# A change to a kernel

A Trainium2 kernel in Tile. Each change is traced through the code before it is run; then its result is given, and at the end why.

## The inputs

From the reference program:

~~~python
D_MODEL = 2048
BATCH = 1
SEQ = 256
DEPTH = 1
GDN_HEADS = 16
GDN_HEAD_K = 128
GDN_HEAD_V = 128
GDN_CONV = 4
GDN_CHUNK = 64
QK_W = GDN_HEADS * GDN_HEAD_K
V_W = GDN_HEADS * GDN_HEAD_V
SC_WIDTH = 2048
SC_CONV = 3
D_FF = -(-8 * D_MODEL // (3 * 256)) * 256
EPS = 1e-6
IN_SIZES = (QK_W, QK_W, V_W, V_W, GDN_HEADS, GDN_HEADS, SC_WIDTH, SC_WIDTH, SC_WIDTH, D_MODEL, D_MODEL)
IN_WIDTH = sum(IN_SIZES)
kernel_name = "hybrid_gdn_shortconv_gated_merge"
_drawn_inputs = setup_inputs
def setup_inputs(seed: int = 0) -> dict:
    key = jax.random.key(seed)
    ks = jax.random.split(key, 17)
    L = DEPTH
    nrm = lambda k, shape, fan_in: jax.random.normal(k, shape, jnp.float32) * (fan_in ** -0.5)
    gain = lambda k, shape: 1.0 + 0.02 * jax.random.normal(k, shape, jnp.float32)
    return {
        "x": jax.random.normal(ks[0], (BATCH, SEQ, D_MODEL), jnp.float32),
        "ln_mix_g": gain(ks[1], (L, D_MODEL)),
        "w_in": nrm(ks[2], (L, D_MODEL, IN_WIDTH), D_MODEL),
        "conv_qkv_w": nrm(ks[3], (L, GDN_CONV, 2 * QK_W + V_W), GDN_CONV),
        "A_log": jnp.log(jax.random.uniform(ks[4], (L, GDN_HEADS), jnp.float32, 1.0, 16.0)),
        "dt_bias": 0.1 * jax.random.normal(ks[5], (L, GDN_HEADS), jnp.float32),
        "gdn_norm_g": gain(ks[6], (L, GDN_HEAD_V)),
        "w_proj_a": nrm(ks[7], (L, V_W, D_MODEL), V_W),
        "conv_sc_w": nrm(ks[8], (L, SC_CONV, SC_WIDTH), SC_CONV),
        "w_proj_b": nrm(ks[9], (L, SC_WIDTH, D_MODEL), SC_WIDTH),
        "w_out": nrm(ks[10], (L, D_MODEL, D_MODEL), D_MODEL),
        "ln_ffn_g": gain(ks[11], (L, D_MODEL)),
        "w_gate": nrm(ks[12], (L, D_MODEL, D_FF), D_MODEL),
        "w_up": nrm(ks[13], (L, D_MODEL, D_FF), D_MODEL),
        "w_down": nrm(ks[14], (L, D_FF, D_MODEL), D_FF),
        "ln_final_g": gain(ks[15], (D_MODEL,)),
    }
def setup_inputs(seed=0):
    import zlib
    import numpy as np
    out = dict(_drawn_inputs(seed))
    spreads = {}
    factors = {'dt_bias': 8.0, 'gdn_norm_g': 8.0, 'ln_ffn_g': 4.446, 'ln_final_g': 2.748}
    for name, (base, spread) in spreads.items():
        noise = np.random.default_rng([zlib.crc32(name.encode()), seed]).standard_normal(out[name].shape)
        drawn = base * np.exp(spread * noise) if base else spread * noise
        out[name] = __import__('jax').numpy.asarray(drawn.astype(out[name].dtype))
    for name, factor in factors.items():
        out[name] = (out[name] * factor).astype(out[name].dtype)
    return out
~~~

## The kernel

This version passes the check below. Parts that the changes do not touch are left out, as marked.

~~~python
import math
from contextlib import ExitStack
import concourse.bass as bass
import concourse.tile as tile
from concourse import mybir
from concourse.masks import make_identity
from concourse._compat import with_exitstack
F32 = mybir.dt.float32
F32R = mybir.dt.float32r
AF = mybir.ActivationFunctionType
ALU = mybir.AluOpType
P = 128
T = 256
D = 2048
KD = D // P
H = 16
HG = 4
NG = H // HG
DFF = 5632
KF = DFF // P
W = 512
EPS = 1e-6
KGRP = 2
AHEAD = 2
# ... lines 25 to 30 stand in the diff
    tc: tile.TileContext,
    x: bass.AP,
    xT: bass.AP,
    w_in: bass.AP,
    w_ba: bass.AP,
    w_pa: bass.AP,
    w_pb: bass.AP,
    w_out: bass.AP,
    w_gate: bass.AP,
    w_up: bass.AP,
    w_down: bass.AP,
    ln_mix: bass.AP,
    ln_ffn: bass.AP,
    ln_fin: bass.AP,
    cqkv: bass.AP,
    csc: bass.AP,
    a_log: bass.AP,
    dt_bias: bass.AP,
    norm_g: bass.AP,
# ... lines 50 to 55 stand in the diff
    SC0 = 4 * NG
    GT0 = SC0 + 3 * NS
    ctx.enter_context(
        tc.manual_schedule(engines={ENG.PE, ENG.Activation, ENG.DVE, ENG.Pool, ENG.SP})
    )
    const = ctx.enter_context(tc.tile_pool(name="const", bufs=1))
    wpool = ctx.enter_context(tc.tile_pool(name="wpool", bufs=2))
    apool = ctx.enter_context(tc.tile_pool(name="apool", bufs=1))
    io = ctx.enter_context(tc.tile_pool(name="io", bufs=2))
    small = ctx.enter_context(tc.tile_pool(name="small", bufs=2))
# ... lines 66 to 69 left out
    def bank(nm):
        return ps_sm.tile([P, 512], F32, tag="sm", name=nm)
    def pair(pool, tag, nm):
        return tuple(
            pool.tile([P, HG, T], F32R, tag=f"{tag}{e}", name=f"{nm}{e}") for e in "hl"
        )
    order = []
    for g in range(NG):
        order += [(w_in[4 * g + i], KD) for i in range(4)]
    order += [(w_in[SC0 + i], KD) for i in range(3 * NS)]
    for br, wp in enumerate((w_pb, w_pa)):
        for n in range(NS):
            order += [(w_in[GT0 + br * NS + n], KD), (wp[n], KD)]
    order += [(w_out[n], KD) for n in range(NS)]
    for n in range(NF):
# ... lines 85 to 91 stand in the diff
            n = nxt[0]
            src, k0 = groups[n]
            raw = wpool.tile([P, KGRP, W], F32, tag="raw", name=f"raw{n}", bufs=4)
# ... lines 95 to 126 stand in the diff
                for m in range(2):
# ... lines 128 to 138 stand in the diff
    nc.sync.dma_start(g_mix, ln_mix)
    ident = const.tile([P, P], F32, name="ident")
    make_identity(nc, ident)
    ones = const.tile([P, P], F32, name="ones")
    nc.gpsimd.memset(ones, 1.0)
    upper = const.tile([P, P], F32, name="upper")
    lower = const.tile([P, P], F32, name="lower")
    nc.gpsimd.affine_select(
# ... lines 147 to 149 left out
    nc.gpsimd.affine_select(
        out=lower, in_=ones, pattern=[[-1, P]], compare_op=ALU.is_gt, fill=0.0,
# ... lines 152 to 155 left out
    def block_rows(dst, src, e, lo, hi):
        nb = P // e
        nc.gpsimd.affine_select(
            out=dst, in_=src, pattern=[[-e, nb], [0, e]], compare_op=ALU.is_ge,
            fill=0.0, base=-lo, channel_multiplier=1,
        )
        nc.gpsimd.affine_select(
            out=dst, in_=dst, pattern=[[e, nb], [0, e]], compare_op=ALU.is_gt,
            fill=0.0, base=hi, channel_multiplier=-1,
        )
    block_rows(
        dmask.rearrange("p (m e) -> p m e", e=BS), ones.rearrange("p (m e) -> p m e", e=BS), BS, 0, BS
# ... lines 168 to 176 left out
    nc.vector.tensor_reduce(
        out=par[:, 1:2], in_=lmask[:, 0, :], op=ALU.add, axis=mybir.AxisListType.X
    )
    nc.vector.tensor_scalar(
        out=par[:, 0:1], in0=par[:, 1:2], scalar1=-1.0 / BS, scalar2=None, op0=ALU.mult
    )
    nc.vector.tensor_scalar(
        out=par[:, 1:2], in0=par[:, 0:1], scalar1=-1.0, scalar2=-1.0, op0=ALU.mult, op1=ALU.add
    )
    lower_r = const.tile([P, P], F32R, name="lower_r")
    nc.vector.tensor_copy(lower_r, lower)
    ones_r = const.tile([P, P], F32R, name="ones_r")
    nc.vector.tensor_copy(ones_r, ones)
    g_ffn = const.tile([P, KD], F32, name="g_ffn")
    wc = const.tile([P, 3 * H, 4], F32, name="wc")
    wsc = const.tile([P, KD, 3], F32, name="wsc")
    alog = const.tile([P, H], F32, name="alog")
    dtb = const.tile([P, H], F32, name="dtb")
# ... lines 195 to 218 stand in the diff
    def rows_tile(nm):
        return io.tile([P, 2, W], F32, tag="rows", name=nm)
    def chan_tile(nm):
        return io.tile([P, HG, T], F32, tag="cv", name=nm)
# ... lines 223 to 243 stand in the diff
    xg = [pair(apool, f"a{n}", f"xg{n}") for n in range(NS)]
    oa = [pair(apool, f"s{n}", f"oa{n}") for n in range(NS)]
    ob = [pair(apool, f"s{NS + n}", f"ob{n}") for n in range(2)]
    pg = ExitStack()
    gp = pg.enter_context(tc.tile_pool(name="gp", bufs=1))
    wba = gp.tile([P, KD, 2 * H], F32, tag="R", name="wba")
    pba = ps_tc.tile([P, 512], F32, tag="tc", name="pba")
    pbv = [
# ... lines 252 to 281 stand in the diff
    gdec_r = const.tile([P, 2, 2, H], F32R, name="gdec_r")
    aj = const.tile([P, H], F32, name="aj")
    def scalars():
        for m in range(2):
            xm = gp.tile([P, D], F32, tag=("kq", "ua")[m], name=f"xm{m}")
            nc.sync.dma_start(xm, x[:, m, :])
            if m == 0:
# ... lines 289 to 334 stand in the diff
        kq, ss = st["kq", g], st["ss", g]
        rows = rows_tile(f"rows_{nm}")
        evac_rows(pt, rows)
# ... lines 338 to 375 stand in the diff
    def post_v(g, pt):
        nm = f"v{g}"
        rows = rows_tile(f"rows_{nm}")
# ... lines 379 to 430 stand in the diff
                )
# ... lines 432 to 523 stand in the diff
            )
        yield
        M = gp.tile(shp, F32, tag="M", name=f"M_{g}")
        Z = gp.tile(shp, F32, tag="Z", name=f"Z_{g}")
        def each(nm, f, done):
            for cp in range(2):
                b = bank(f"{nm}_{g}_{cp}")
                bv = b.rearrange("p (c i n) -> p c i n", c=2, i=2)
                for c in range(2):
                    for i in range(2):
                        f(bv[:, c, i, :], 2 * cp + c, i)
# ... lines 535 to 554 stand in the diff
            yield
        v = st["v", g]
        u = gp.tile([P, 2, HG, P], F32, tag="M", name=f"u_{g}")
        w = gp.tile([P, HG, P], F32, tag="c32", name=f"w_{g}")
        def quad(nm, f):
            b = bank(nm)
            bv = b.rearrange("p (c n) -> p c n", n=P)
            for c in range(HG):
                f(bv[:, c, :], c)
# ... lines 564 to 584 stand in the diff
        zs = st["z", g]
        ssq = small.tile([P, 2, HG], F32, tag="so", name=f"so_{g}")
        ov = gp.tile([P, 2, HG, P], F32, tag="Z", name=f"ov_{g}")
# ... lines 588 to 633 stand in the diff
        evac_rows(pc, rows)
        yield
        ph_ = None
        while ("h", n) not in st:
# ... lines 638 to 644 stand in the diff
        yield
        y = chan_tile(f"sy{n}")
        st["y", n] = y
        for hp in range(2):
            ch = to_channels(rows, f"sc{n}", hp)
            for j in range(2):
                c = 2 * hp + j
                conv(ch[:, j, :], lambda i: wsc[:, HG * n + c, i:i + 1], 3, y[:, c, :])
            yield
    def post_b(n, pt):
        rows = rows_tile(f"scb{n}")
        evac_rows(pt, rows)
        yield
        y = st["y", n]
        for hp in range(2):
# ... lines 660 to 666 stand in the diff
    for n in range(NS):
        if n == 2:
            drain(last)
# ... lines 670 to 676 stand in the diff
        st["h", n] = product(xg, KD, f"sch{n}")
        pt = product(xg, KD, f"scb{n}")
        lastb = spawn(post_b(n, pt))
    mg = [
        lp.tile([P, 2, W], F32, tag=f"s{2 * NS + n // 2}{'hl'[n % 2]}", name=f"mg{n}") for n in range(NS)
    ]
    mm_ = []
    def post_m(n):
        yield
        hi, lo = mm_[n]
        for hp in range(2):
            ch = to_channels(mg[n], f"m{n}", hp)
            sl = slice(2 * hp, 2 * hp + 2)
            split(hi[:, sl, :], lo[:, sl, :], ch)
            yield
    for br, src in enumerate((ob, oa)):
        for n in range(NS):
            pt = product(xg, KD, f"gate{br}{n}")
            sg = rows_tile(f"sg_{br}_{n}")
            evac_rows(pt, sg, AF.Sigmoid)
            if br == 0 and n == 0:
                drain(lastb)
# ... lines 699 to 708 stand in the diff
    hg = [pair(apool, f"a{n}", f"hg{n}") for n in range(NS)]
    ssh = const.tile([P, 2, NS], F32, name="ssh")
    rh = const.tile([P, 2], F32, name="rh")
    def post_h(n):
# ... lines 713 to 719 stand in the diff
            for j in range(2):
                c = 2 * hp + j
                split(
                    hg[n][0][:, c, :], hg[n][1][:, c, :], ch[:, j, :],
                    scale=g_ffn[:, HG * n + c:HG * n + c + 1],
                )
# ... lines 726 to 739 stand in the diff
        yield
        hi, lo = ff[n]
        for hp in range(2):
            ch = to_channels(sg, f"ff{n}", hp)
            sl = slice(2 * hp, 2 * hp + 2)
            split(hi[:, sl, :], lo[:, sl, :], ch)
            yield
    for n in range(NF):
        pt = product(hg, KD, f"fg{n}")
        if n == 0:
# ... lines 750 to 759 stand in the diff
        ff.append(pair(apool if n < NS + 2 else lp, f"s{n}", f"ff{n}"))
# ... lines 761 to 791 stand in the diff
    KT = w.shape[0] // P
    return np.ascontiguousarray(
        np.stack([w[:, c:c + W].reshape(KT, P, W).transpose(1, 0, 2) for c in cols])
    )
def kernel(**inputs):
    import numpy as np
    import concourse.bacc as _bacc
    from concourse.bass_utils import run_bass_kernel_spmd as _run
# ... lines 800 to 802 left out
    q0, k0, v0, z0, ba0 = 0, D, 2 * D, 3 * D, 4 * D
    b0 = ba0 + 2 * H
    c0, h0, ga0, gb0 = b0 + D, b0 + 2 * D, b0 + 3 * D, b0 + 4 * D
    cols = []
    for g in range(NG):
        cols += [k0 + g * W, q0 + g * W, v0 + g * W, z0 + g * W]
    for n in range(D // W):
        cols += [c0 + n * W, h0 + n * W, b0 + n * W]
    for n in range(D // W):
        cols.append(gb0 + n * W)
    for n in range(D // W):
        cols.append(ga0 + n * W)
    dc = [n * W for n in range(D // W)]
    fc = [n * W for n in range(DFF // W)]
    arrays_l = [
        ("x", np.ascontiguousarray(x.reshape(2, P, D).transpose(1, 0, 2))),
        ("xT", np.ascontiguousarray(x.T.reshape(KD, P, T).transpose(1, 0, 2))),
        ("w_in", _chunks(w_in, cols)),
        ("w_ba", np.ascontiguousarray(w_in[:, ba0:ba0 + 2 * H].reshape(KD, P, 2 * H).transpose(1, 0, 2))),
# ... lines 822 to 827 left out
        ("ln_mix", np.ascontiguousarray(a["ln_mix_g"][0].reshape(KD, P).T)),
        ("ln_ffn", np.ascontiguousarray(a["ln_ffn_g"][0].reshape(KD, P).T)),
        ("ln_fin", np.ascontiguousarray(np.broadcast_to(a["ln_final_g"], (P, D)))),
# ... lines 831 to 838 left out
    for name, arr in arrays_l:
        arrays[f"in_{name}_dram"] = arr
        args.append(
            nc.dram_tensor(f"in_{name}_dram", arr.shape, mybir.dt.from_np(arr.dtype), kind="ExternalInput").ap()
        )
    args.append(nc.dram_tensor("out_0_dram", (P, 2, D), F32, kind="ExternalOutput").ap())
# ... lines 845 to 849 left out
~~~

## The check

Each version is built for the chip and then run in the instruction-level simulator with its race detector on. The run must end, and the outputs must be finite and agree with the reference within bounds. A version can fail by a data race, a semaphore race, a deadlock, NaN or inf, wrong values, a read of memory that it has not written, or a refusal by the build. The simulator fills memory that was never written with NaN and refuses most reads of bytes that still belong to an earlier tile. Tile gives a tile its slot at its first write; tiles of one tag take their slots in the order in which the code first writes them, while other ready work may be reordered; a deadlock over slots is found when the kernel is built.

## Change 1, to the kernel above

~~~diff
--- before.py
+++ after.py
@@ -25,6 +25,39 @@
 BS = 16
 LEVELS = (16, 32, 64)
 ENG = mybir.EngineType
+class Pace:
+    RATE = {"act": (200.0, 0.84), "dve": (70.0, 1.04), "pool": (100.0, 2.3)}
+    def __init__(self):
+        self.t = {"pe": 0.0, "act": 0.0, "dve": 0.0, "pool": 0.0}
+        self.chain = None
+    def spend(self, eng, ns):
+        start = self.t[eng] if self.chain is None else max(self.t[eng], self.chain)
+        self.t[eng] = start + ns
+        if self.chain is not None:
+            self.chain = self.t[eng]
+class Lane:
+    def __init__(self, pace, eng, key):
+        self.pace, self.eng, self.key = pace, eng, key
+    def __getattr__(self, name):
+        f = getattr(self.eng, name)
+        def call(*a, **k):
+            out = k["out"] if "out" in k else a[0]
+            n = math.prod(out.shape[1:])
+            if name == "dma_start":
+                if self.pace.chain is not None:
+                    self.pace.chain += 2800.0
+            elif self.key == "pe":
+                one = name == "transpose"
+                rhs = None if one else (k["rhs"] if "rhs" in k else a[2])
+                cyc = 2 * n if one else n if rhs.dtype == F32R else 4 * n
+                self.pace.spend("pe", max(60, cyc) / 2.4 + 3.0)
+            else:
+                if name == "tensor_reduce":
+                    n = math.prod((k["in_"] if "in_" in k else a[1]).shape[1:])
+                fixed, rate = Pace.RATE[self.key]
+                self.pace.spend(self.key, fixed + rate * n)
+            return f(*a, **k)
+        return call
 @with_exitstack
 def tile_gdn_shortconv_layer(
     ctx: ExitStack,
@@ -50,6 +83,11 @@
     out: bass.AP,
 ):
     nc = tc.nc
+    pace = Pace()
+    pe = Lane(pace, nc.tensor, "pe")
+    act = Lane(pace, nc.scalar, "act")
+    dve = Lane(pace, nc.vector, "dve")
+    pool = Lane(pace, nc.gpsimd, "pool")
     PS = bass.MemoryType.PSUM
     NS = D // W
     NF = DFF // W
@@ -85,7 +123,7 @@
         order += [(w_gate[n], KD), (w_up[n], KD)]
     order += [(w_down[n], KF) for n in range(NS)]
     groups = [(src, k0) for src, KT in order for k0 in range(0, KT, KGRP)]
-    ready = {}
+    ready, freed = {}, {}
     nxt = [0, 0]
     def ensure(i):
         while nxt[0] <= min(i, len(groups) - 1):
@@ -95,32 +133,39 @@
             nc.sync.dma_start(raw, src[:, k0:k0 + KGRP, :])
             wh = wpool.tile([P, KGRP, W], F32R, tag="wh", name=f"wh{n}", bufs=AHEAD + 1)
             wl = wpool.tile([P, KGRP, W], F32R, tag="wl", name=f"wl{n}", bufs=AHEAD + 1)
-            nc.scalar.copy(wh, raw)
-            nc.vector.tensor_tensor(wl, raw, wh, op=ALU.subtract)
-            ready[n] = (wh, wl)
+            chain, pace.chain = pace.chain, freed.get(n - AHEAD - 1, 0.0)
+            act.copy(wh, raw)
+            dve.tensor_tensor(wl, raw, wh, op=ALU.subtract)
+            ready[n] = (wh, wl, pace.chain)
+            pace.chain = chain
             nxt[0] += 1
     tasks = []
-    def step():
+    def step(force=False):
         for t in list(tasks):
+            if not force and t[1] > pace.t["pe"]:
+                continue
+            pace.chain = t[1]
             try:
-                next(t)
+                next(t[0])
+                t[1] = pace.chain
             except StopIteration:
                 tasks.remove(t)
+            pace.chain = None
     def drain(t):
         while t in tasks:
-            step()
-    def spawn(t):
+            step(True)
+    def spawn(gen):
+        t = [gen, pace.t["pe"]]
         tasks.append(t)
         return t
-    def product(stat, KT, nm, before=None):
+    def product(stat, KT, nm, after=None):
         pt = [ps_mm.tile([P, W], F32, tag="mm", name=f"mm{m}_{nm}") for m in range(2)]
         for k0 in range(0, KT, KGRP):
-            if before is not None:
-                before(k0)
             i = nxt[1]
             nxt[1] += 1
             ensure(i)
-            wh, wl = ready.pop(i)
+            wh, wl, at = ready.pop(i)
+            pace.t["pe"] = max(pace.t["pe"], at)
             for j in range(KGRP):
                 k = k0 + j
                 hi, lo = stat[k // HG]
@@ -128,11 +173,14 @@
                     sl = slice(m * P, (m + 1) * P)
                     trio = ((hi, wh), (lo, wh), (hi, wl))
                     for e, (a, w) in enumerate(trio):
-                        nc.tensor.matmul(
+                        pe.matmul(
                             pt[m], a[:, k % HG, sl], w[:, j, :],
                             start=(k == 0 and e == 0), stop=(k == KT - 1 and e == 2),
                         )
-            ensure(i + AHEAD + (before is None))
+            freed[i] = pace.t["pe"]
+            if after is not None:
+                after(k0 // KGRP)
+            ensure(i + AHEAD + 1)
             step()
         return pt
     g_mix = const.tile([P, KD], F32, name="g_mix")
@@ -195,24 +243,24 @@
     ng = const.tile([P, P], F32, name="ng")
     def split(hi, lo, src, scale=None):
         if scale is None:
-            nc.scalar.copy(hi, src)
-            nc.vector.tensor_tensor(lo, src, hi, op=ALU.subtract)
+            act.copy(hi, src)
+            dve.tensor_tensor(lo, src, hi, op=ALU.subtract)
         else:
-            nc.scalar.activation(hi, src, AF.Copy, scale=scale)
-            nc.vector.scalar_tensor_tensor(
+            act.activation(hi, src, AF.Copy, scale=scale)
+            dve.scalar_tensor_tensor(
                 out=lo, in0=src, scalar=scale, in1=hi, op0=ALU.mult, op1=ALU.subtract
             )
     def rsqrt(v, n, nm, scale):
         t = small.tile([P, n], F32, tag=f"rs_t{n}", name=f"rst_{nm}")
-        nc.vector.tensor_scalar(out=t, in0=v, scalar1=scale, scalar2=EPS, op0=ALU.mult, op1=ALU.add)
+        dve.tensor_scalar(out=t, in0=v, scalar1=scale, scalar2=EPS, op0=ALU.mult, op1=ALU.add)
         y = small.tile([P, n], F32, tag=f"rs_y{n}", name=f"rsy_{nm}")
-        nc.scalar.activation(y, t, AF.Ln)
-        nc.scalar.activation(y, y, AF.Exp, scale=-0.5)
+        act.activation(y, t, AF.Ln)
+        act.activation(y, y, AF.Exp, scale=-0.5)
         u = small.tile([P, n], F32, tag=f"rs_u{n}", name=f"rsu_{nm}")
-        nc.vector.tensor_tensor(u, y, y, op=ALU.mult)
-        nc.vector.tensor_tensor(u, u, t, op=ALU.mult)
-        nc.vector.tensor_scalar(out=u, in0=u, scalar1=-0.5, scalar2=1.5, op0=ALU.mult, op1=ALU.add)
-        nc.vector.tensor_tensor(y, y, u, op=ALU.mult)
+        dve.tensor_tensor(u, y, y, op=ALU.mult)
+        dve.tensor_tensor(u, u, t, op=ALU.mult)
+        dve.tensor_scalar(out=u, in0=u, scalar1=-0.5, scalar2=1.5, op0=ALU.mult, op1=ALU.add)
+        dve.tensor_tensor(y, y, u, op=ALU.mult)
         return y, t
     def bc(ap, n):
         return ap.unsqueeze(2).broadcast_to([P, ap.shape[1], n])
@@ -223,21 +271,21 @@
     rx = const.tile([P, 2], F32, name="rx")
     def evac_rows(pt, dst, func=AF.Copy):
         for m in range(2):
-            nc.scalar.activation(dst[:, m, :], pt[m], func, scale=rx[:, m:m + 1])
+            act.activation(dst[:, m, :], pt[m], func, scale=rx[:, m:m + 1])
     def to_channels(rows, nm, hp):
         b = ps_tc.tile([P, 512], F32, tag="tc", name=f"tc_{nm}_{hp}")
         bv = b.rearrange("p (h t) -> p h t", t=T)
         for j in range(2):
             c = 2 * hp + j
             for m in range(2):
-                nc.tensor.transpose(
+                pe.transpose(
                     bv[:, j, m * P:(m + 1) * P], rows[:, m, c * P:(c + 1) * P], ident
                 )
         return bv
     def conv(src, wt, taps, y):
-        nc.vector.tensor_scalar(out=y, in0=src, scalar1=wt(taps - 1), scalar2=None, op0=ALU.mult)
+        act.activation(y, src, AF.Copy, scale=wt(taps - 1))
         for s in range(1, taps):
-            nc.vector.scalar_tensor_tensor(
+            dve.scalar_tensor_tensor(
                 out=y[:, s:], in0=src[:, :T - s], scalar=wt(taps - 1 - s), in1=y[:, s:],
                 op0=ALU.mult, op1=ALU.add,
             )
@@ -252,30 +300,34 @@
         pba[:, 0:2 * H],
         ps_tc.tile([P, 512], F32, tag="tc", name="pbb")[:, 0:2 * H],
     ]
-    def load_x(k0):
-        if k0 % HG:
+    xqs = []
+    def load_x(n):
+        xt = io.tile([P, HG, T], F32, tag="rows", name=f"xt{n}")
+        nc.sync.dma_start(xt, xT[:, n * HG:n * HG + HG, :])
+        xq = chan_tile(f"xq{n}")
+        xqs.append(xq)
+        hi, lo = xg[n]
+        dve.tensor_tensor(xq, xt, bc(g_mix[:, n * HG:n * HG + HG], T), op=ALU.mult)
+        dve.tensor_copy(hi, xq)
+        dve.tensor_tensor(lo, xq, hi, op=ALU.subtract)
+    def after_first(i):
+        if i % 2 == 0:
             return
-        n = k0 // HG
-        xt = io.tile([P, HG, T], F32, tag="rows", name=f"xt{n}")
-        nc.sync.dma_start(xt, xT[:, k0:k0 + HG, :])
-        if n == 0:
-            ensure(0)
-            nc.sync.dma_start(wba, w_ba)
-        xq = chan_tile(f"xq{n}")
-        hi, lo = xg[n]
+        n = i // 2
         for j in range(HG):
-            k = k0 + j
-            nc.vector.tensor_scalar(
-                out=xq[:, j, :], in0=xt[:, j, :], scalar1=g_mix[:, k:k + 1], scalar2=None, op0=ALU.mult
-            )
-            split(hi[:, j, :], lo[:, j, :], xq[:, j, :])
-        for j in range(HG):
-            k = k0 + j
+            k = HG * n + j
             for m in range(2):
-                nc.tensor.matmul(
-                    pbv[m], xq[:, j, m * P:(m + 1) * P], wba[:, k, :],
+                pe.matmul(
+                    pbv[m], xqs[n][:, j, m * P:(m + 1) * P], wba[:, k, :],
                     start=(k == 0), stop=(k == KD - 1),
                 )
+        if n + 2 < NS:
+            load_x(n + 2)
+    load_x(0)
+    ensure(0)
+    load_x(1)
+    ensure(1)
+    nc.sync.dma_start(wba, w_ba)
     ssx = const.tile([P, 2], F32, name="ssx")
     beta = const.tile([P, 2, H], F32, name="beta")
     gdec = const.tile([P, 2, H], F32, name="gdec")
@@ -289,46 +341,51 @@
                 nc.sync.dma_start(wc, cqkv)
                 nc.sync.dma_start(alog, a_log)
                 nc.sync.dma_start(dtb, dt_bias)
-            nc.scalar.activation(xm, xm, AF.Square, accum_out=ssx[:, m:m + 1])
+            act.activation(xm, xm, AF.Square, accum_out=ssx[:, m:m + 1])
         nc.sync.dma_start(ng, norm_g)
         nc.sync.dma_start(wsc, csc)
         nc.sync.dma_start(g_ffn, ln_ffn)
         rx_, _ = rsqrt(ssx, 2, "x", 1.0 / D)
-        nc.vector.tensor_copy(rx, rx_)
+        dve.tensor_copy(rx, rx_)
     def scalars2():
+        yield
         ba = small.tile([P, 2, 2 * H], F32, tag="ba", name="ba", bufs=1)
         for m in range(2):
-            nc.vector.tensor_scalar(
+            dve.tensor_scalar(
                 out=ba[:, m, :], in0=pbv[m], scalar1=rx[:, m:m + 1], scalar2=None, op0=ALU.mult
             )
-        nc.scalar.activation(beta, ba[:, :, 0:H], AF.Sigmoid)
+        act.activation(beta, ba[:, :, 0:H], AF.Sigmoid)
         sx = small.tile([P, 2, H], F32, tag="spx", name="sp_x", bufs=1)
-        nc.vector.tensor_tensor(
+        dve.tensor_tensor(
             sx, ba[:, :, H:2 * H], dtb.unsqueeze(1).broadcast_to([P, 2, H]), op=ALU.add
         )
         sa = small.tile([P, 2, H], F32, tag="spa", name="sp_a", bufs=1)
-        nc.vector.scalar_tensor_tensor(
+        dve.scalar_tensor_tensor(
             out=sa, in0=sx, scalar=-1.0, in1=sx, op0=ALU.mult, op1=ALU.min
         )
-        nc.scalar.activation(sa, sa, AF.Exp)
-        nc.scalar.activation(sa, sa, AF.Ln, bias=1.0)
-        nc.vector.scalar_tensor_tensor(
+        act.activation(sa, sa, AF.Exp)
+        act.activation(sa, sa, AF.Ln, bias=1.0)
+        dve.scalar_tensor_tensor(
             out=sa, in0=sx, scalar=0.0, in1=sa, op0=ALU.max, op1=ALU.add
         )
-        nc.scalar.activation(alog, alog, AF.Exp)
-        nc.vector.scalar_tensor_tensor(
+        act.activation(alog, alog, AF.Exp)
+        dve.scalar_tensor_tensor(
             out=gdec, in0=sa, scalar=-1.0, in1=alog.unsqueeze(1).broadcast_to([P, 2, H]),
             op0=ALU.mult, op1=ALU.mult,
         )
-        nc.vector.tensor_copy(gdec_r[:, 0], gdec)
-        nc.vector.tensor_tensor(gdec_r[:, 1], gdec, gdec_r[:, 0], op=ALU.subtract)
+        yield
+        dve.tensor_copy(gdec_r[:, 0], gdec)
+        dve.tensor_tensor(gdec_r[:, 1], gdec, gdec_r[:, 0], op=ALU.subtract)
         yield
         b = bank("aj")
-        nc.tensor.matmul(b[:, :H], lower, gdec[:, 0, :], start=True, stop=True)
-        nc.vector.tensor_copy(aj, b[:, :H])
+        pe.matmul(b[:, :H], lower, gdec[:, 0, :], start=True, stop=True)
+        dve.tensor_copy(aj, b[:, :H])
+        st["gdec"] = True
     st = {}
     def post_qk(g, qk, pt):
         nm = f"{'kq'[qk]}{g}"
+        while g > 0 and ("gram", g - 1) not in st:
+            yield
         if qk == 0:
             st["kq", g] = gp.tile([P, HG, 2, T], F32, tag="kq", name=f"kq_{g}")
             st["ss", g] = small.tile([P, 2, 2, HG], F32, tag="ss", name=f"ss_{g}")
@@ -338,38 +395,43 @@
         yield
         y = chan_tile(f"cv_{nm}")
         off = H if qk == 0 else 0
-        ch = [to_channels(rows, nm, hp) for hp in range(2)]
-        for c in range(HG):
-            conv(ch[c // 2][:, c % 2, :], lambda i: wc[:, off + HG * g + c, i:i + 1], 4, y[:, c, :])
-            if c % 2:
-                nc.scalar.activation(kq[:, c - 1:c + 1, qk, :], y[:, c - 1:c + 1, :], AF.Silu)
+        for hp in range(2):
+            ch = to_channels(rows, nm, hp)
+            yield
+            for j in range(2):
+                c = 2 * hp + j
+                conv(ch[:, j, :], lambda i: wc[:, off + HG * g + c, i:i + 1], 4, y[:, c, :])
                 yield
+            act.activation(kq[:, c - 1:c + 1, qk, :], y[:, c - 1:c + 1, :], AF.Silu)
         sq = chan_tile(f"sq_{nm}")
-        nc.scalar.activation(sq, kq[:, :, qk, :], AF.Square)
+        act.activation(sq, kq[:, :, qk, :], AF.Square)
         yield
         sb = bank(f"ssb_{nm}")
         for m in range(2):
             for c in range(HG):
-                nc.tensor.matmul(
+                pe.matmul(
                     sb[:, m * HG + c:m * HG + c + 1], sq[:, c, m * P:(m + 1) * P], ones[:, 0:1],
                     start=True, stop=True,
                 )
-        nc.vector.tensor_copy(
+        dve.tensor_copy(
             ss[:, :, qk, :], sb[:, :2 * HG].rearrange("p (m c) -> p m c", c=HG)
         )
+        st["kk" if qk == 0 else "qq", g] = True
         if qk == 0:
             return
+        while ("kk", g) not in st:
+            yield
         yield
         r_, t_ = rsqrt(ss.rearrange("p m q c -> p (m q c)"), 4 * HG, f"qk{g}", 1.0)
         rr = r_.rearrange("p (m q c) -> p m q c", m=2, q=2)
         tt = t_.rearrange("p (m q c) -> p m q c", m=2, q=2)
         s_ = small.tile([P, 2, HG], F32, tag="s_", name=f"s_{g}")
-        nc.vector.tensor_tensor(s_, rr[:, :, 0, :], rr[:, :, 0, :], op=ALU.mult)
-        nc.vector.tensor_tensor(s_, s_, beta[:, :, HG * g:HG * g + HG], op=ALU.mult)
+        dve.tensor_tensor(s_, rr[:, :, 0, :], rr[:, :, 0, :], op=ALU.mult)
+        dve.tensor_tensor(s_, s_, beta[:, :, HG * g:HG * g + HG], op=ALU.mult)
         vs = small.tile([P, 2, HG], F32, tag="vs", name=f"vs_{g}")
-        nc.vector.tensor_tensor(vs, tt[:, :, 0, :], rr[:, :, 0, :], op=ALU.mult)
+        dve.tensor_tensor(vs, tt[:, :, 0, :], rr[:, :, 0, :], op=ALU.mult)
         rq = small.tile([P, 2, HG], F32, tag="rq", name=f"rq_{g}")
-        nc.vector.tensor_scalar(
+        dve.tensor_scalar(
             out=rq, in0=rr[:, :, 1, :], scalar1=float(P) ** -0.5, scalar2=None, op0=ALU.mult
         )
         st["sc", g] = (s_, vs, rq)
@@ -379,52 +441,54 @@
         evac_rows(pt, rows)
         yield
         y = chan_tile(f"cv_{nm}")
-        ch = [to_channels(rows, nm, hp) for hp in range(2)]
-        for c in range(HG):
-            conv(ch[c // 2][:, c % 2, :], lambda i: wc[:, 2 * H + HG * g + c, i:i + 1], 4, y[:, c, :])
-            if c % 2:
-                nc.scalar.activation(y[:, c - 1:c + 1, :], y[:, c - 1:c + 1, :], AF.Silu)
+        for hp in range(2):
+            ch = to_channels(rows, nm, hp)
+            yield
+            for j in range(2):
+                c = 2 * hp + j
+                conv(ch[:, j, :], lambda i: wc[:, 2 * H + HG * g + c, i:i + 1], 4, y[:, c, :])
                 yield
+            act.activation(y[:, c - 1:c + 1, :], y[:, c - 1:c + 1, :], AF.Silu)
+        while ("sc", g) not in st or g > 0 and ("done", g - 1) not in st:
+            yield
         vs = st["sc", g][1]
         v = gp.tile([P, 2, HG, P], F32, tag="v", name=f"v_{g}")
         for m in range(2):
             b = bank(f"vt_{g}_{m}")
             for c in range(HG):
-                nc.tensor.transpose(
+                pe.transpose(
                     b[:, c * P:(c + 1) * P], y[:, c, m * P:(m + 1) * P], ident
                 )
-            nc.vector.tensor_tensor(
+            dve.tensor_tensor(
                 v[:, m], b.rearrange("p (c n) -> p c n", n=P), bc(vs[:, m, :], P), op=ALU.mult
             )
         st["v", g] = v
     def post_z(g, pt):
         zs = gp.tile([P, 2, HG, P], F32, tag="z", name=f"zs_{g}")
         for m in range(2):
-            nc.scalar.activation(
+            act.activation(
                 zs[:, m].rearrange("p c n -> p (c n)"), pt[m], AF.Silu, scale=rx[:, m:m + 1]
             )
-            nc.gpsimd.tensor_tensor(
+            pool.tensor_tensor(
                 zs[:, m], zs[:, m], ng.unsqueeze(1).broadcast_to([P, HG, P]), op=ALU.mult
             )
         st["z", g] = zs
     def core(g):
-        while ("sc", g) not in st or ("done", g - 1) not in st and g > 0:
-            yield
-        kq = st["kq", g]
-        s_, vs, rq = st["sc", g]
+        while "gdec" not in st or g > 0 and ("done", g - 1) not in st:
+            yield
         hs = slice(HG * g, HG * g + HG)
         up_b = upper.unsqueeze(1).broadcast_to([P, HG, P])
         gd = [gp.tile([P, 2, HG, P], F32R, tag=f"b{m}", name=f"gd{m}_{g}") for m in range(2)]
         for m in range(2):
             for e in range(2):
-                nc.vector.tensor_tensor(gd[m][:, e], up_b, bc(gdec_r[:, e, m, hs], P), op=ALU.mult)
+                dve.tensor_tensor(gd[m][:, e], up_b, bc(gdec_r[:, e, m, hs], P), op=ALU.mult)
         yield
         em = gp.tile([P, HG, 2, P], F32, tag="M", name=f"em_{g}")
         em2 = gp.tile([P, HG, P], F32, tag="c32", name=f"em2_{g}")
         for blk in range(3):
             b = bank(f"dec_{g}_{blk}")
             for e in range(2):
-                nc.tensor.matmul(
+                pe.matmul(
                     b, ones_r if blk == 1 else lower_r,
                     gd[min(blk, 1)][:, e].rearrange("p c n -> p (c n)"),
                     start=(e == 0), stop=(e == 1),
@@ -432,92 +496,98 @@
             bv = b.rearrange("p (c n) -> p c n", n=P)
             if blk == 1:
                 for c in range(HG):
-                    nc.scalar.activation(
+                    act.activation(
                         em[:, c, blk, :], bv[:, c, :], AF.Exp, bias=aj[:, HG * g + c:HG * g + c + 1]
                     )
             else:
                 dst = em2 if blk else em[:, :, 0, :]
-                nc.scalar.activation(dst, bv, AF.Exp)
-                nc.gpsimd.tensor_tensor(dst, dst, up_b, op=ALU.mult)
-        yield
+                act.activation(dst, bv, AF.Exp)
+                pool.tensor_tensor(dst, dst, up_b, op=ALU.mult)
+            yield
+        yield
+        while ("sc", g) not in st:
+            yield
+        kq = st["kq", g]
+        s_, vs, rq = st["sc", g]
         ua = gp.tile([P, HG, 2, 3, P], F32, tag="ua", name=f"ua_{g}")
         for cp in range(2):
             for c in (2 * cp, 2 * cp + 1):
                 b = bank(f"gr0_{g}_{c}")
-                nc.tensor.matmul(
+                pe.matmul(
                     b, kq[:, c, 0, 0:P], kq[:, c].rearrange("p q t -> p (q t)"), start=True, stop=True
                 )
-                nc.vector.scalar_tensor_tensor(
+                dve.scalar_tensor_tensor(
                     out=ua[:, c, :, 0:2, :], in0=b.rearrange("p (q i n) -> p q i n", q=2, i=2),
                     scalar=s_[:, 0, c:c + 1],
                     in1=em[:, c, 0:2, :].unsqueeze(1).broadcast_to([P, 2, 2, P]),
                     op0=ALU.mult, op1=ALU.mult,
                 )
-            yield
+                yield
             b = bank(f"gr1_{g}_{cp}")
             bv = b.rearrange("p (c q n) -> p c q n", c=2, q=2)
             for j in range(2):
                 c = 2 * cp + j
-                nc.tensor.matmul(
+                pe.matmul(
                     bv[:, j], kq[:, c, 0, P:T], kq[:, c, :, P:T], start=True, stop=True
                 )
-                nc.vector.scalar_tensor_tensor(
+                dve.scalar_tensor_tensor(
                     out=ua[:, c, :, 2, :], in0=bv[:, j], scalar=s_[:, 1, c:c + 1],
                     in1=em2[:, c, :].unsqueeze(1).broadcast_to([P, 2, P]),
                     op0=ALU.mult, op1=ALU.mult,
                 )
             yield
+        st["gram", g] = True
         NM = 2 * HG
         NB = P // BS
         ud = ua[:, :, 0, 0:3:2, :]
         c32 = gp.tile([P, HG, 2, 32], F32, tag="c32", name=f"c32_{g}")
         for q in range(4):
             qs = slice(32 * q, 32 * q + 32)
-            nc.vector.tensor_copy(c32[qs], ud[qs, :, :, 32 * q:32 * q + 32])
+            dve.tensor_copy(c32[qs], ud[qs, :, :, 32 * q:32 * q + 32])
         c16 = gp.tile([P, HG, 2, BS], F32, tag="c16", name=f"c16_{g}")
-        nc.vector.tensor_scalar(
+        dve.tensor_scalar(
             out=c16, in0=c32[:, :, :, 0:BS], scalar1=par[:, 0:1], scalar2=None, op0=ALU.mult
         )
-        nc.vector.scalar_tensor_tensor(
+        dve.scalar_tensor_tensor(
             out=c16, in0=c32[:, :, :, BS:32], scalar=par[:, 1:2], in1=c16, op0=ALU.mult, op1=ALU.add
         )
         d0 = dram.tile([NM, P, BS], F32, tag="d0", name=f"d0_{g}")
-        nc.gpsimd.dma_start(d0.rearrange("m p c -> p m c"), c16.rearrange("p h i c -> p (h i) c"))
+        pool.dma_start(d0.rearrange("m p c -> p m c"), c16.rearrange("p h i c -> p (h i) c"))
         ub = gp.tile([NM * NB, BS, BS], F32, tag="ub", name=f"ub_{g}")
-        nc.gpsimd.dma_start(ub, d0.rearrange("m (b r) c -> (m b) r c", r=BS))
+        pool.dma_start(ub, d0.rearrange("m (b r) c -> (m b) r c", r=BS))
         def masked(li):
             t = gp.tile([P, HG, 2, P], F32, tag=f"b{li}", name=f"b{li}_{g}")
             mk = lmask[:, li, :].unsqueeze(1).broadcast_to([P, 2, P])
             for c in range(HG):
-                nc.gpsimd.tensor_tensor(t[:, c], ud[:, c], mk, op=ALU.mult)
+                pool.tensor_tensor(t[:, c], ud[:, c], mk, op=ALU.mult)
             return t
+        at = pace.chain
         bm = [masked(li) for li in range(len(LEVELS))]
-        for _ in range(3):
-            yield
+        pace.chain = at
+        yield
         rb = gp.tile([NM * NB, BS, BS], F32, tag="rb", name=f"rb_{g}")
-        nc.vector.memset(rb, 0.0)
-        nc.vector.memset(rb.rearrange("p r c -> p (r c)")[:, 0:BS * BS:BS + 1], 1.0)
+        dve.memset(rb, 0.0)
+        dve.memset(rb.rearrange("p r c -> p (r c)")[:, 0:BS * BS:BS + 1], 1.0)
         tmp = gp.tile([NM * NB, BS, BS], F32, tag="tb", name=f"tb_{g}")
         for i in range(1, BS):
-            nc.vector.tensor_tensor(
+            dve.tensor_tensor(
                 tmp[:, 0:i, 0:i], rb[:, 0:i, 0:i],
                 ub[:, 0:i, i].unsqueeze(1).broadcast_to([NM * NB, i, i]), op=ALU.mult,
             )
-            nc.vector.tensor_reduce(
+            dve.tensor_reduce(
                 out=rb[:, 0:i, i], in_=tmp[:, 0:i, 0:i], op=ALU.add, axis=mybir.AxisListType.X
             )
-            if i in (6, 11):
+            if i in (6, 9, 12, 14):
                 yield
         d1 = dram.tile([NM, P, BS], F32, tag="d1", name=f"d1_{g}")
-        nc.gpsimd.dma_start(d1.rearrange("m (b r) c -> (m b) r c", r=BS), rb)
+        pool.dma_start(d1.rearrange("m (b r) c -> (m b) r c", r=BS), rb)
         rc = gp.tile([P, NM, BS], F32, tag="c16", name=f"rc_{g}")
-        nc.gpsimd.dma_start(rc, d1.rearrange("m p c -> p m c"))
-        for _ in range(3):
-            yield
+        pool.dma_start(rc, d1.rearrange("m p c -> p m c"))
+        yield
         shp = [P, HG, 2, P]
         R = gp.tile(shp, F32, tag="R", name=f"R_{g}")
         for c in range(NM):
-            nc.vector.tensor_tensor(
+            dve.tensor_tensor(
                 R[:, c // 2, c % 2, :].rearrange("p (b e) -> p b e", e=BS),
                 rc[:, c, :].unsqueeze(1).broadcast_to([P, NB, BS]),
                 dmask.rearrange("p (b e) -> p b e", e=BS), op=ALU.mult,
@@ -535,20 +605,20 @@
                 done(slice(2 * cp, 2 * cp + 2), bv)
         for li in range(2):
             each(
-                "fl", lambda o, c, i: nc.tensor.transpose(o, R[:, c, i, :], ident),
-                lambda s, o: nc.scalar.copy(M[:, s], o),
+                "fl", lambda o, c, i: pe.transpose(o, R[:, c, i, :], ident),
+                lambda s, o: act.copy(M[:, s], o),
             )
             yield
             each(
-                "z", lambda o, c, i: nc.tensor.matmul(
+                "z", lambda o, c, i: pe.matmul(
                     o, bm[li][:, c, i, :], M[:, c, i, :], start=True, stop=True),
-                lambda s, o: nc.scalar.copy(Z[:, s], o),
+                lambda s, o: act.copy(Z[:, s], o),
             )
             yield
             each(
-                "y", lambda o, c, i: nc.tensor.matmul(
+                "y", lambda o, c, i: pe.matmul(
                     o, Z[:, c, i, :], R[:, c, i, :], start=True, stop=True),
-                lambda s, o: nc.vector.tensor_tensor(R[:, s], R[:, s], o, op=ALU.subtract),
+                lambda s, o: dve.tensor_tensor(R[:, s], R[:, s], o, op=ALU.subtract),
             )
             yield
         while ("v", g) not in st:
@@ -564,21 +634,21 @@
             return bv
         for m in range(2):
             if m == 1:
-                b = quad(f"uc_{g}", lambda o, c: nc.tensor.matmul(
+                b = quad(f"uc_{g}", lambda o, c: pe.matmul(
                     o, ua[:, c, 0, 1, :], u[:, 0, c, :], start=True, stop=True))
-                nc.vector.tensor_tensor(v[:, 1], v[:, 1], b, op=ALU.subtract)
+                dve.tensor_tensor(v[:, 1], v[:, 1], b, op=ALU.subtract)
                 yield
-            b = quad(f"uw_{g}_{m}", lambda o, c: nc.tensor.matmul(
+            b = quad(f"uw_{g}_{m}", lambda o, c: pe.matmul(
                 o, R[:, c, m, :], v[:, m, c, :], start=True, stop=True))
-            nc.scalar.copy(w, b)
-            yield
-            b = quad(f"ut_{g}_{m}", lambda o, c: nc.tensor.matmul(
+            act.copy(w, b)
+            yield
+            b = quad(f"ut_{g}_{m}", lambda o, c: pe.matmul(
                 o, bm[2][:, c, m, :], w[:, c, :], start=True, stop=True))
-            nc.vector.tensor_tensor(v[:, m], v[:, m], b, op=ALU.subtract)
-            yield
-            b = quad(f"u_{g}_{m}", lambda o, c: nc.tensor.matmul(
+            dve.tensor_tensor(v[:, m], v[:, m], b, op=ALU.subtract)
+            yield
+            b = quad(f"u_{g}_{m}", lambda o, c: pe.matmul(
                 o, R[:, c, m, :], v[:, m, c, :], start=True, stop=True))
-            nc.scalar.copy(u[:, m], b)
+            act.copy(u[:, m], b)
             yield
         while ("z", g) not in st:
             yield
@@ -588,46 +658,48 @@
         for m in range(2):
             def om(o, c):
                 if m == 0:
-                    nc.tensor.matmul(o, ua[:, c, 1, 0, :], u[:, 0, c, :], start=True, stop=True)
+                    pe.matmul(o, ua[:, c, 1, 0, :], u[:, 0, c, :], start=True, stop=True)
                 else:
-                    nc.tensor.matmul(o, ua[:, c, 1, 1, :], u[:, 0, c, :], start=True, stop=False)
-                    nc.tensor.matmul(o, ua[:, c, 1, 2, :], u[:, 1, c, :], start=False, stop=True)
+                    pe.matmul(o, ua[:, c, 1, 1, :], u[:, 0, c, :], start=True, stop=False)
+                    pe.matmul(o, ua[:, c, 1, 2, :], u[:, 1, c, :], start=False, stop=True)
             b = quad(f"o{m}_{g}", om)
-            nc.vector.tensor_tensor(ov[:, m], b, bc(rq[:, m, :], P), op=ALU.mult)
             for c in range(HG):
                 jk = small.tile([P, P], F32, tag="jk", name=f"jk_{g}_{m}_{c}", bufs=1)
-                nc.scalar.activation(jk, ov[:, m, c, :], AF.Square, accum_out=ssq[:, m, c:c + 1])
-            nc.gpsimd.tensor_tensor(ov[:, m], ov[:, m], zs[:, m], op=ALU.mult)
+                act.activation(
+                    jk, b[:, c, :], AF.Square, scale=rq[:, m, c:c + 1], accum_out=ssq[:, m, c:c + 1]
+                )
+            dve.tensor_tensor(ov[:, m], b, zs[:, m], op=ALU.mult)
             yield
         ro, _ = rsqrt(ssq.rearrange("p m c -> p (m c)"), 2 * HG, f"o{g}", 1.0 / P)
-        for m in range(2):
-            nc.vector.tensor_tensor(ov[:, m], ov[:, m], bc(ro[:, m * HG:(m + 1) * HG], P), op=ALU.mult)
-        yield
+        dve.tensor_tensor(ro, ro, rq.rearrange("p m c -> p (m c)"), op=ALU.mult)
+        for m in range(2):
+            dve.tensor_tensor(ov[:, m], ov[:, m], bc(ro[:, m * HG:(m + 1) * HG], P), op=ALU.mult)
         yield
         for hp in range(2):
             b = bank(f"oc_{g}_{hp}")
             bv = b.rearrange("p (h t) -> p h t", t=T)
             for j in range(2):
                 for m in range(2):
-                    nc.tensor.transpose(bv[:, j, m * P:(m + 1) * P], ov[:, m, 2 * hp + j, :], ident)
+                    pe.transpose(bv[:, j, m * P:(m + 1) * P], ov[:, m, 2 * hp + j, :], ident)
             sl = slice(2 * hp, 2 * hp + 2)
             split(oa[g][0][:, sl, :], oa[g][1][:, sl, :], bv)
+            yield
         st["done", g] = True
     last = None
     for g in range(NG):
+        pt = product(xg, KD, f"k{g}", after=None if g else after_first)
         if g == 0:
-            pt = product(xg, KD, f"k{g}", before=load_x)
             scalars()
             spawn(scalars2())
-        else:
-            pt = product(xg, KD, f"k{g}")
         spawn(post_qk(g, 0, pt))
+        last = spawn(core(g))
         pt = product(xg, KD, f"q{g}")
         spawn(post_qk(g, 1, pt))
-        last = spawn(core(g))
         pt = product(xg, KD, f"v{g}")
         spawn(post_v(g, pt))
         pt = product(xg, KD, f"z{g}")
+        while g and ("done", g - 1) not in st:
+            step(True)
         post_z(g, pt)
     def post_p(n, pc, ph):
         rows = rows_tile(f"scc{n}")
@@ -638,7 +710,7 @@
             yield
         ph_ = st["h", n]
         for m in range(2):
-            nc.vector.scalar_tensor_tensor(
+            dve.scalar_tensor_tensor(
                 out=rows[:, m, :], in0=ph_[m], scalar=rx[:, m:m + 1], in1=rows[:, m, :],
                 op0=ALU.mult, op1=ALU.mult,
             )
@@ -660,7 +732,7 @@
             ch = to_channels(rows, f"scb{n}", hp)
             sl = slice(2 * hp, 2 * hp + 2)
             yv = y[:, sl, :]
-            nc.vector.tensor_tensor(yv, yv, ch, op=ALU.mult)
+            dve.tensor_tensor(yv, yv, ch, op=ALU.mult)
             split(ob[n][0][:, sl, :], ob[n][1][:, sl, :], yv)
             yield
     lp = None
@@ -670,7 +742,7 @@
             pg.close()
             lp = ctx.enter_context(tc.tile_pool(name="late", bufs=1))
             xh = lp.tile([P, 2, D], F32, name="xh")
-            nc.gpsimd.dma_start(xh, x)
+            pool.dma_start(xh, x)
             ob += [pair(lp, f"s{NS + i}", f"ob{i}") for i in (2, 3)]
         pt = product(xg, KD, f"scc{n}")
         spawn(post_p(n, pt, None))
@@ -699,10 +771,10 @@
             pt = product(src, KD, f"proj{br}{n}")
             for m in range(2):
                 if br == 0:
-                    nc.vector.tensor_tensor(mg[n][:, m, :], pt[m], sg[:, m, :], op=ALU.mult)
+                    dve.tensor_tensor(mg[n][:, m, :], pt[m], sg[:, m, :], op=ALU.mult)
                 else:
-                    nc.vector.tensor_tensor(sg[:, m, :], pt[m], sg[:, m, :], op=ALU.mult)
-                    nc.vector.tensor_tensor(mg[n][:, m, :], mg[n][:, m, :], sg[:, m, :], op=ALU.add)
+                    dve.tensor_tensor(sg[:, m, :], pt[m], sg[:, m, :], op=ALU.mult)
+                    dve.tensor_tensor(mg[n][:, m, :], mg[n][:, m, :], sg[:, m, :], op=ALU.add)
             if br == 1:
                 mm_.append(pair(apool if n < 2 else lp, f"s{NS + n}", f"m{n}"))
                 lastm = spawn(post_m(n))
@@ -713,7 +785,7 @@
         cs = slice(n * W, (n + 1) * W)
         jk = rows_tile(f"jkh{n}")
         for m in range(2):
-            nc.scalar.activation(jk[:, m, :], xh[:, m, cs], AF.Square, accum_out=ssh[:, m, n:n + 1])
+            act.activation(jk[:, m, :], xh[:, m, cs], AF.Square, accum_out=ssh[:, m, n:n + 1])
         yield
         for hp in range(2):
             ch = to_channels(xh[:, :, cs], f"h{n}", hp)
@@ -726,14 +798,14 @@
             yield
         if n == NS - 1:
             sst = const.tile([P, 2], F32, name="sst")
-            nc.vector.tensor_reduce(out=sst, in_=ssh, op=ALU.add, axis=mybir.AxisListType.X)
+            dve.tensor_reduce(out=sst, in_=ssh, op=ALU.add, axis=mybir.AxisListType.X)
             r_, _ = rsqrt(sst, 2, "h", 1.0 / D)
-            nc.vector.tensor_copy(rh, r_)
+            dve.tensor_copy(rh, r_)
     for n in range(NS):
         cs = slice(n * W, (n + 1) * W)
         pt = product(mm_, KD, f"out{n}")
         for m in range(2):
-            nc.vector.tensor_tensor(xh[:, m, cs], pt[m], xh[:, m, cs], op=ALU.add)
+            dve.tensor_tensor(xh[:, m, cs], pt[m], xh[:, m, cs], op=ALU.add)
         lasth = spawn(post_h(n))
     ff = []
     def post_f(n, sg):
@@ -750,10 +822,10 @@
             drain(lasth)
         sg = rows_tile(f"fsg{n}")
         for m in range(2):
-            nc.scalar.activation(sg[:, m, :], pt[m], AF.Silu, scale=rh[:, m:m + 1])
+            act.activation(sg[:, m, :], pt[m], AF.Silu, scale=rh[:, m:m + 1])
         pt = product(hg, KD, f"fu{n}")
         for m in range(2):
-            nc.vector.scalar_tensor_tensor(
+            dve.scalar_tensor_tensor(
                 out=sg[:, m, :], in0=pt[m], scalar=rh[:, m:m + 1], in1=sg[:, m, :],
                 op0=ALU.mult, op1=ALU.mult,
             )
@@ -761,31 +833,31 @@
         lastf = spawn(post_f(n, sg))
     lnf = [io.tile([P, D // 2], F32, tag="cv", name=f"lnf{i}") for i in range(2)]
     for i in range(2):
-        nc.gpsimd.dma_start(lnf[i], ln_fin[:, i * (D // 2):(i + 1) * (D // 2)])
+        pool.dma_start(lnf[i], ln_fin[:, i * (D // 2):(i + 1) * (D // 2)])
     ssy = const.tile([P, 2, NS], F32, name="ssy")
     for n in range(NS):
         cs = slice(n * W, (n + 1) * W)
         pt = product(ff, KF, f"dn{n}")
         jk = rows_tile(f"jky{n}")
         for m in range(2):
-            nc.vector.tensor_tensor(xh[:, m, cs], pt[m], xh[:, m, cs], op=ALU.add)
-            nc.scalar.activation(jk[:, m, :], xh[:, m, cs], AF.Square, accum_out=ssy[:, m, n:n + 1])
-        for m in range(2):
-            nc.vector.tensor_tensor(
+            dve.tensor_tensor(xh[:, m, cs], pt[m], xh[:, m, cs], op=ALU.add)
+            act.activation(jk[:, m, :], xh[:, m, cs], AF.Square, accum_out=ssy[:, m, n:n + 1])
+        for m in range(2):
+            dve.tensor_tensor(
                 xh[:, m, cs], xh[:, m, cs], lnf[n // 2][:, (n % 2) * W:(n % 2 + 1) * W], op=ALU.mult
             )
     sty = const.tile([P, 2], F32, name="sty")
-    nc.vector.tensor_reduce(out=sty, in_=ssy, op=ALU.add, axis=mybir.AxisListType.X)
+    dve.tensor_reduce(out=sty, in_=ssy, op=ALU.add, axis=mybir.AxisListType.X)
     ry, _ = rsqrt(sty, 2, "y", 1.0 / D)
     for n in range(2):
         cs = slice(n * (D // 2), (n + 1) * (D // 2))
         for m in range(2):
             if m == 0:
-                nc.vector.tensor_scalar(
+                dve.tensor_scalar(
                     out=xh[:, m, cs], in0=xh[:, m, cs], scalar1=ry[:, m:m + 1], scalar2=None, op0=ALU.mult
                 )
             else:
-                nc.scalar.activation(xh[:, m, cs], xh[:, m, cs], AF.Copy, scale=ry[:, m:m + 1])
+                act.activation(xh[:, m, cs], xh[:, m, cs], AF.Copy, scale=ry[:, m:m + 1])
             nc.sync.dma_start(out[:, m, cs], xh[:, m, cs])
 def _chunks(w, cols):
     import numpy as np
~~~

### Trace

1. Hunks in order.
 - `Pace` and `Lane`: a Python time model and engine wrappers that forward every call.
 - Weight stream: `ready` gains a time, `freed` is new, `ensure(i + AHEAD + 1)` always (`raw` 4 slots, `wh`/`wl` 3).
 - `step`/`drain`/`spawn`: a task runs only when its modelled time has passed, unless forced.
 - `conv`: first tap moves to ScalarE. `load_x`/`after_first`: x preload, tags `rows` and `cv` (2 slots each), `pbv` in tag `tc`.
 - `scalars2`: extra yields and `st["gdec"]`.
 - `post_qk`, `post_v`, `core`: new waits on `gram`, `kk`, `sc`, `done`; more yields; `core` is spawned before the q product; forced steps precede `post_z`.
 - Output norm: `ssq` comes from PSUM with `scale=rq`, and `rq` is folded into `ro`.
 - The rest: renames to the lanes.

2. Lane. Does each call have `out` or a first positional output? `act.copy(wh, raw)`, `pe.transpose(bv…, …, ident)`, `dve.memset(rb, 0.0)` and `dve.tensor_reduce(out=…)` all do. Matmul reads `a[2].dtype`, the third positional argument at each printed site. DMA goes through `name == "dma_start"`. The name `pool` is shadowed in `pair` only by its own parameter. `f(*a, **k)` forwards unchanged.

3. Weight slots. Trip i=0: `ensure(0)`, matmuls, then `ensure(3)` emits 2 and 3; `wh3` reuses slot 0, whose matmuls are already emitted. Trip i=50 emits 53 over slot 50 mod 3, again after its matmuls. At the end `min(i, len(groups) - 1)` stops it. No tile is written ahead of its slot's last reader.

4. x preload. `load_x(0)` and `load_x(1)` fill `xg[0]` and `xg[1]`; groups 0 and 1 read `xg[0]`. After i=1, `after_first` does the `pbv` matmuls on `xqs[0]`, then `load_x(2)` takes the slot of `xq0`, whose last read has just been issued. Group 4 reads `xg[2]`, written two groups earlier; group 6 reads `xg[3]`, written after i=3. `wba` is loaded before i=1. `g_mix` is loaded at the top. Every read has its writer.

5. `pbv` against `to_channels`. With the new first yield in `scalars2`, can k0's transposes reach tag `tc` before `pbv` is read? Tasks are in list order: `scalars2`, then `post_qk`. Step one: `scalars2` yields with its time unchanged, and `post_qk` evacuates. Step two: `scalars2` is eligible and emits the `ba` reads, then `post_qk` may transpose. Closed by the list order and the unchanged chain.

6. Conv. `act.activation(y, src, AF.Copy, scale=wt(taps - 1))` reads PSUM and writes SBUF with a [P,1] scale. The Trainium skill's ScalarE page states per-partition pointer scale operands and that PSUM operands work. The full T columns are written, so `y[:, s:]` is defined. After the inner loop c is 2·hp+1, so `c - 1:c + 1` covers both channels of the pair.

7. Waits on flags: is there a cycle? k(g) and q(g) wait for `gram` g-1; core(g-1) sets it after `sc` g-1, which needs k and q of g-1. core(g) waits for `gdec` and `done` g-1. v(g) waits for `sc` g and `done` g-1. `done` g-1 needs v and z of g-1, and z(g-1) is posted before group g. The forced loop before `post_z(g)` needs only group g-1's tasks. Acyclic, so Python terminates. `st["kq", g]` is made by the k task, earlier in the list with the older time, so q finds it.

8. Tags of one slot. `kq_{g+1}` follows `gram` g, after the last printed read of `kq` in the gram matmuls. `gd` in `b0`/`b1`, `em` in `M` and `em2` in `c32` are written only after `done` g-1, and their readers are emitted before `bm`, `M_g` and `c32_g`. `v_g` and `zs_g` wait for `done` g-1. `R_0` follows all `wba` reads. `rq` has two slots, and `rq_{g+2}` follows `gram` g+1, hence `done` g.

9. Tag `cv`, two slots, and v holds one while it waits. If k, q and v were all in conversion, `cv_q`'s first ScalarE write could wait on a later ScalarE Silu of k: a cycle. Does that happen?
 - A product has 8 steps of about 12 matmuls, 2.6 µs. g=0: k starts in the q product, q in v, v in z, a product apart.
 - g≥2: core(g-1) has emitted `gd` by z(g-1)'s end. Then three `dec` steps, one empty, six gram steps, and the flag: about 11 steps, modelled at 1.5 to 2.4 µs each, so a few skips at most. k(g) evacuates in the q(g) product, about step 4.
 - k needs some 10 steps, ending near the middle of v(g); q's `cv` starts near step 3 of v(g), v's near step 3 of z(g). At most two are live when a third is first written. `sq_q` can take the slot of `cv_q`, already read.
 The margin is several steps. No cycle is found, though it rests on the pacing.

10. `mm` and `rows`. The pool sizes are in left-out lines. k's evacuation in the q product precedes v's matmuls, and q's comes at the first step of v, so two pairs would suffice. `rows`: k's is read by its second `to_channels` before v's `evac_rows`; q's overlaps at most one other. `tc` is held across a yield by at most two tasks, by the same staggering.

11. Late phases: can pacing leave a product reading unwritten tiles? fg0 reads `hg[3]` from group 6, while `drain(lasth)` comes after it. `post_h(3)` needs about 3 steps of roughly 1.3 to 1.9 µs, and six steps come before group 6. `mm_[3]` in out0 likewise: `post_m` takes three steps. `ff[10]` is read at group 20. `st["y", n]` is set near the second step of scb, before `post_b` reads it. `ob` is guarded by `drain(lastb)`. All written first, with two or more steps to spare.

12. Output norm. Formerly ov = o·rq, ssq = Σ ov², result ov·zs·ro. Now Square with `scale=rq` sums (rq·o)², `ov = b·zs`, and `ro` is multiplied by `rq` in the same (m c) order. Algebraically equal. VectorE has one PSUM input, which the Trainium skill's PSUM page allows.

13. Weighing. No certain fault appears. The riskiest new access is the paced emission order over two-slot tags, above all `cv`, and over the mm tiles behind the `gram` wait, closed by about 11 core steps against 16 available and by `while g and ("done", g - 1) not in st: step(True)`. Next is the fg0 read of `hg[3]`, with steps to spare. The version is expected to pass; the leftover risk is a slot deadlock.

Verdict before the run: it passes the check (chance of passing: 77 in 100).

### Result

The version passed the check.

## Why change 1 passed

A near version read memory that it had not written, or went out of bounds:

~~~text
RuntimeError: Attempt to read data for sbuf tensor gdec_r_178 (id: 57) accessed memory that's uninitialized
~~~

From that version to this one:

~~~diff
--- before.py
+++ after.py
@@ -381,7 +381,10 @@
         pe.matmul(b[:, :H], lower, gdec[:, 0, :], start=True, stop=True)
         dve.tensor_copy(aj, b[:, :H])
+        st["gdec"] = True
     st = {}
     def post_qk(g, qk, pt):
         nm = f"{'kq'[qk]}{g}"
+        while g > 0 and ("gram", g - 1) not in st:
+            yield
         if qk == 0:
             st["kq", g] = gp.tile([P, HG, 2, T], F32, tag="kq", name=f"kq_{g}")
@@ -472,5 +475,5 @@
         st["z", g] = zs
     def core(g):
-        while ("done", g - 1) not in st and g > 0:
+        while "gdec" not in st or g > 0 and ("done", g - 1) not in st:
             yield
         hs = slice(HG * g, HG * g + HG)
@@ -534,4 +537,5 @@
                 )
             yield
+        st["gram", g] = True
         NM = 2 * HG
         NB = P // BS
~~~

The easiest place to break is the first core step of group 0. `gdec_r` is written only in the third `next` call on `scalars2`: the change gives it a leading `yield` and another before `dve.tensor_copy(gdec_r[:, 0], gdec)`. `aj` is written in the fourth. Yet `core(0)` is now spawned straight after the k product, with the same start time.

In the near version `while ("done", g - 1) not in st and g > 0` is false at once for g = 0. The first step lets `scalars2` stop at its leading `yield`, and the same pass over the list lets `core(0)` emit the `gd` multiplies by `bc(gdec_r[:, e, m, hs], P)`. The read is emitted before any write, so there is no earlier write to depend on. The message names `gdec_r_178` as uninitialized, which fits that read.

Here `while "gdec" not in st or g > 0 and ("done", g - 1) not in st` holds the core until `st["gdec"] = True`, set after the `aj` copy, so both `gdec_r` and `aj` are written first. The rule, a read must follow its write in emission order, comes from the code and the message. The `gram` lines guard `kq` separately; their removal alone was not run.

On a chip. No chip run of this version is shown, and a pass in the simulator leaves that open.

The trace in hindsight. The forecast was right. Steps 7 and 8 decided it, by the flags and the reuse of single-slot tags. Step 7 quotes the wait on `gdec` but asks only whether the waits form a cycle. No step asks whether `gdec_r` and `aj` are written before core 0 reads them, which is what the near run breaks; step 5 tests list order for `pbv` only. Steps 9 and 10 rested on pacing estimates and unseen pool sizes; the pass settles in the build and simulator that no slot deadlock arises, and that the unforced reads of step 11 find their writes.

To carry over. When a generator task gains a yield before a write, or its consumer is spawned earlier, walk the first steps in list order and find the flag, or the list order itself, that keeps the consumer's first read after that write, for group 0 as well.
